# A change to a kernel

A Trainium2 kernel in Tile for eight cores. Each change is traced through the code before it is run; then its result is given, and at the end why.

## The inputs

From the reference program:

~~~python
D_MODEL = 1024
BATCH = 1
SEQ = 2048
DEPTH = 1
N_META = 16
D_MIX = D_MODEL
GLA_HEADS = 4
GLA_DK = D_MIX // 4 // GLA_HEADS
GLA_DV = D_MIX // 2 // GLA_HEADS
GLA_RANK = 16
GLA_TAU = 16.0
GLA_CHUNK = 64
GLA_PAD = GLA_CHUNK - N_META
SWA_HEADS = 8
SWA_KV_HEADS = 2
SWA_GROUP = SWA_HEADS // SWA_KV_HEADS
SWA_HD = D_MIX // 2 // SWA_HEADS
SWA_WINDOW = 128
SWA_BLOCK = 128
ROPE_DIM = SWA_HD // 4
ROPE_THETA = 500000.0
D_FF = 4 * D_MODEL
EPS = 1e-5
IN_SIZES = (GLA_HEADS * GLA_DK,
            GLA_HEADS * GLA_DK,
            GLA_HEADS * GLA_DV,
            GLA_HEADS * GLA_DV,
            GLA_RANK,
            SWA_HEADS * SWA_HD,
            SWA_KV_HEADS * SWA_HD,
            SWA_KV_HEADS * SWA_HD)
D_IN = sum(IN_SIZES)
kernel_name = "hybrid_gla_swa_sink_meta_layer"
_drawn_inputs = setup_float32
def setup_float32(seed: int = 0) -> dict:
    key = jax.random.key(0)
    ks = jax.random.split(key, 14)
    f32 = jnp.float32
    nrm = lambda k, shape, s: jax.random.normal(k, shape, f32) * s
    return {
        "x": nrm(ks[0], (BATCH, SEQ, D_MODEL), 1.0),
        "meta_tokens": nrm(ks[1], (N_META, D_MODEL), 1.0),
        "norm_mix_w": 1.0 + nrm(ks[2], (DEPTH, D_MODEL), 0.02),
        "w_in": nrm(ks[3], (DEPTH, D_MODEL, D_IN), D_MODEL ** -0.5),
        "w_gate_up": nrm(ks[4], (DEPTH, GLA_RANK, GLA_HEADS * GLA_DK), GLA_RANK ** -0.5),
        "b_gate": nrm(ks[5], (DEPTH, GLA_HEADS * GLA_DK), 0.1),
        "gla_norm_w": 1.0 + nrm(ks[6], (DEPTH, GLA_DV), 0.02),
        "sinks": nrm(ks[7], (DEPTH, SWA_HEADS), 1.0),
        "w_out": nrm(ks[8], (DEPTH, D_MIX, D_MODEL), D_MIX ** -0.5),
        "norm_ff_w": 1.0 + nrm(ks[9], (DEPTH, D_MODEL), 0.02),
        "w_ff1": nrm(ks[10], (DEPTH, D_MODEL, D_FF), D_MODEL ** -0.5),
        "w_ff2": nrm(ks[11], (DEPTH, D_FF, D_MODEL), D_FF ** -0.5),
        "final_norm_w": 1.0 + nrm(ks[12], (D_MODEL,), 0.02),
    }
def setup_float32(seed=0):
    import zlib
    import numpy as np
    out = dict(_drawn_inputs(seed))
    spreads = {}
    factors = {'norm_mix_w': 3.112,
     'b_gate': 2.82,
     'gla_norm_w': 6.356,
     'sinks': 64.0,
     'norm_ff_w': 10.108,
     'final_norm_w': 8.265}
    for name, (base, spread) in spreads.items():
        noise = np.random.default_rng([zlib.crc32(name.encode()), seed]).standard_normal(out[name].shape)
        drawn = base * np.exp(spread * noise) if base else spread * noise
        out[name] = __import__('jax').numpy.asarray(drawn.astype(out[name].dtype))
    for name, factor in factors.items():
        out[name] = (out[name] * factor).astype(out[name].dtype)
    return out
def setup_inputs():
    return {k: jnp.asarray(v).astype(jnp.bfloat16) for k, v in setup_float32(0).items()}
~~~

## The kernel

This version passes the check below. Parts that the changes do not touch are left out, as marked.

~~~python
import numpy as np
import ml_dtypes
import concourse.bass as bass
import concourse.tile as tile
from concourse import mybir
from concourse.libnrt import PhysicalAddress, get_dma_mask_from_physical, logical_to_physical_core_id
F32 = mybir.dt.float32
BF = mybir.dt.bfloat16
U16 = mybir.dt.uint16
ACT = mybir.ActivationFunctionType
ALU = mybir.AluOpType
AX = mybir.AxisListType
EPS = 1e-5
NEG = -1e30
GROUPS = [list(range(8))]
def input_shard_spec():
    return {}
def _consts():
    P = 128
    ar = np.arange(P)
    ident = np.eye(P)
    rot = np.zeros((P, P))
    for h in range(2):
        for d in range(8):
            rot[h * 64 + d + 8, h * 64 + d] = -1.0
            rot[h * 64 + d, h * 64 + d + 8] = 1.0
    e0 = np.zeros((P, P))
    e1 = np.zeros((P, P))
    for m in range(P):
        e0[m % 64, m] = 1.0
        e1[64 + m % 64, m] = 1.0
    rep = np.zeros((P, P))
    for h in range(8):
        for j in range(16):
            rep[j, h * 16 + j] = 1.0
    cmt = (ar[:, None] <= ar[None, :]).astype(float)
    tril = cmt.T.copy()
    vmm = np.zeros((P, 8))
    for h in range(8):
        vmm[h * 16:(h + 1) * 16, h] = 1.0
    parts = dict(cmt=cmt, rot=rot, e0=e0, e1=e1, rep=rep, tril=tril, vmm=vmm)
    offs, o = {}, 0
    for k, v in parts.items():
        offs[k] = (o, o + v.shape[1])
        o += v.shape[1]
    shared = np.concatenate(list(parts.values()), axis=1).astype(ml_dtypes.bfloat16)
    inv = 1.0 / (500000.0 ** (np.arange(0, 16, 2, dtype=np.float64) / 16))
    rope = np.zeros((8, P, 800))
    aux = np.zeros((8, P, 84), np.float32)
    for c in range(8):
        pos = np.concatenate([16 + 256 * c - 128 + np.arange(384), np.arange(16)]).astype(np.float64)
        ang = inv[:, None] * pos[None, :]
        cos = np.ones((64, 400))
# ... lines 54 to 56 left out
        rope[c] = np.concatenate([np.tile(cos, (2, 1)), np.tile(sin, (2, 1))], axis=1)
# ... lines 58 to 69 left out
def kernel(tc: tile.TileContext, ins: dict, outs: list) -> None:
# ... lines 71 to 77 left out
    NSH = shared_np.shape[1]
    x2 = ins["x"][0]
    w_in = ins["w_in"][0].rearrange("(k p) c -> p k c", p=128)
    w_out = ins["w_out"][0].rearrange("(k p) c -> p k c", p=128)
# ... lines 82 to 86 left out
    with ExitStack() as es:
        cp = es.enter_context(tc.tile_pool(name="cp", bufs=1))
        wk = es.enter_context(tc.tile_pool(name="wk", bufs=2))
        ps = es.enter_context(tc.tile_pool(name="ps", bufs=4, space=bass.MemoryType.PSUM))
        php = es.enter_context(tc.tile_pool(name="ph", bufs=1))
        wp = es.enter_context(tc.tile_pool(name="wp", bufs=1))
        dr = es.enter_context(tc.tile_pool(name="dr", bufs=1, space=bass.MemoryType.DRAM))
        def T(shape, dt=BF, name="t"):
            return cp.tile(shape, dt, name=name)
        def PH(off, shape, dt=BF, name="ph"):
            return php.tile(shape, dt, name=name, offset=off)
# ... lines 98 to 101 left out
        def W(shape, dt=BF, name="w", bufs=2):
            tag, bufs = tags.get(name, (name, bufs))
            return wk.tile(shape, dt, name=name, tag=tag, bufs=bufs)
        nb = dict(acc=2, tr=2, f=2, o=2)
        def PA(shape=(128, 512), dt=F32, name="pa", tag="acc"):
            return ps.tile(list(shape), dt, name=name, tag=tag, bufs=nb[tag])
        def PT(shape, dt=BF, name="pt", tag="tr"):
            return ps.tile(list(shape), dt, name=name, tag=tag, bufs=nb[tag])
        def PO(shape=(128, 512), dt=F32, name="po"):
            return ps.tile(list(shape), dt, name=name, tag="o", bufs=2)
        V, S, PE, G = nc.vector, nc.scalar, nc.tensor, nc.gpsimd
# ... lines 113 to 122 left out
        ident = T([128, 128], name="ident")
        nc.scalar.dma_start(out=ident[:], in_=ident_d[:, :])
        vec = T([32, 128], name="vec")
        vec2 = T([32, 128], name="vec2")
        wgu = T([128, 256], name="wgu")
# ... lines 128 to 136 left out
        def C(k):
            a, b = offs[k]
            return sh[:, a:b]
        wg = {}
        sizes = dict(b=(1536, 2064), a=(0, 512), d=(512, 1024), c=(2064, 2320), e=(1024, 1536))
        o = 0
        woff = {}
        for k, (lo, hi) in sizes.items():
            woff[k] = o
            o += 8 * (hi - lo) * 2
        hpid = (pid * 256 + 1920) % 2048
        rope = T([128, 800], name="rope")
        aux = T([128, 84], F32, name="aux")
        for k, (lo, hi) in sizes.items():
            t = wp.tile([128, 8, hi - lo], BF, name="win_" + k, offset=woff[k])
# ... lines 152 to 154 left out
            else:
                nc.sync.dma_start(out=t[:], in_=w_in[:, :, lo:hi])
            wg[k] = t
            if k == "d":
                nc.sync.dma_start(out=xhm[:, 0, :], in_=x2[bass.ds(hpid, 128), :])
                nc.sync.dma_start(out=aux[:], in_=aux_d[bass.ds(pid, 1)].rearrange("o p f -> (o p) f"))
                nc.sync.dma_start(out=rope[:], in_=rope_d[bass.ds(pid, 1)].rearrange("o p f -> (o p) f"))
            if k == "c":
                nc.sync.dma_start(out=sh[:], in_=shared_d[:, :])
                t, lo, hi = wb_late
                nc.sync.dma_start(out=t[:, :, 128:], in_=w_in[:, :, lo + 128:hi])
                snk = T([128, 8], name="snk")
                nc.sync.dma_start(out=snk[:], in_=ins["sinks"][0].partition_broadcast(128))
        wo = wp.tile([128, 8, 1024], BF, name="wo", offset=69888)
        for i in range(2):
            nc.sync.dma_start(out=wo[:, :, i * 512:(i + 1) * 512], in_=w_out[:, :, i * 512:(i + 1) * 512])
        fnw = T([128, 1024], name="fnw")
        w1t = []
        held = []
        for i in range(8):
            t = wp.tile([128, 8, 512], BF, name=f"w1_{i}", offset=37120 + i * 8192 if i < 4 else (i - 4) * 8192)
            d = nc.sync.dma_start(out=t[:], in_=w1[:, :, i * 512:(i + 1) * 512])
            w1t.append(t)
            if i:
                held.append(d.ins)
        held.append(nc.sync.dma_start(out=fnw[:], in_=ins["final_norm_w"][:].partition_broadcast(128)).ins)
        w2off = [86272, 90368, 32768] + [69888 + j * 4096 for j in range(4)] + [37120 + j * 4096 for j in range(8)] + [0]
        w2t = []
        for i in range(16):
            t = wp.tile([128, 2, 1024], BF, name=f"w2_{i}", offset=w2off[i])
# ... lines 185 to 187 left out
        d0 = T([128, 2, 272], name="d0")
# ... lines 189 to 194 left out
        G.memset(bdm[64:128, 128:256], 1.0)
        epst = T([128, 1], F32, name="epst")
        V.memset(epst[:], EPS)
        onet = T([128, 1], F32, name="onet")
        V.memset(onet[:], 1.0)
        def cols(v, name):
            pv_ = PT([128, 32])
            PE.transpose(pv_[:], v[:], ident[0:32, 0:32])
            t = T([128, 32], F32, name=name)
            V.tensor_copy(out=t[:], in_=pv_[:])
            return t
        vecT = cols(vec, "vecT")
        nwc, bg = vecT[:, 0:8], vecT[:, 8:10]
        def rstd_of(ss, n, dim, name, rows=128):
            l = W([128, n], F32, name=name + "l")
            S.activation(out=l[0:rows], in_=ss, func=ACT.Ln, scale=1.0 / dim, bias=epst[0:rows])
            r = W([128, n], F32, name=name + "r")
            S.activation(out=r[0:rows], in_=l[0:rows], func=ACT.Exp, scale=-0.5)
            return r
        def evac_scaled(dst, src, col):
            V.tensor_tensor(out=dst[:, 0:4], in0=src[:, 0:4, :], in1=col[:, 0:4, None].to_broadcast([128, 4, 128]), op=ALU.mult)
            for k in range(4, 8):
                S.activation(out=dst[:, k], in_=src[:, k, :], func=ACT.Copy, scale=col[:, k:k + 1])
        uT = PH(0, [128, 8, 512], name="uT")
        G.memset(uT[:, :, 400:512], 0.0)
        def load_norm(s):
            rows = 16 if s == 3 else 128
            sq = W([128, 1024], BF, name="sq")
            ss = W([128, 1], F32, name="ss")
            xs = (xhm[:, 0], xo[:, 0], xo[:, 1], xhm[0:16, 1])[s]
            if s >= 2:
                S.activation(out=sq[0:rows], in_=xs, func=ACT.Square, accum_out=ss[0:rows])
            else:
                V.scalar_tensor_tensor(out=sq[:], in0=xs, scalar=1.0, in1=xs, op0=ALU.mult, op1=ALU.mult, accum_out=ss[:])
            r = rstd_of(ss[0:rows], 1, 1024, "rx", rows)
            xn = W([128, 1024], BF, name="xn")
            V.tensor_scalar(out=xn[0:rows], in0=xs, scalar1=r[0:rows], scalar2=None, op0=ALU.mult)
            pt = PT([128, 8, rows], tag=("tr", "tr", "f", "o")[s])
            for k in range(8):
                PE.transpose(pt[:, k, :], xn[0:rows, k * 128:(k + 1) * 128], ident[0:rows, 0:rows])
            if s == 3:
                V.tensor_tensor(out=uT[:, :, 384:400], in0=pt[:], in1=nwc[:, :, None].to_broadcast([128, 8, 16]), op=ALU.mult)
            else:
                evac_scaled(uT[:, :, s * 128:(s + 1) * 128], pt, nwc)
        for s in (3, 1, 2):
            load_norm(s)
        def projT(w, c0, lo, hi, dst):
            for k in range(8):
                PE.matmul(dst, lhsT=w[:, k, c0:c0 + 128], rhs=uT[:, k, lo:hi], start=(k == 0), stop=(k == 7))
        def projN(w, c0, n, slot, dst):
            for k in range(8):
                PE.matmul(dst, lhsT=uT[:, k, slot * 128:(slot + 1) * 128], rhs=w[:, k, c0:c0 + n], start=(k == 0), stop=(k == 7))
        s16 = 1.0 / 16.0
        pl = PA([128, 272])
        projT(wg["b"], 0, 128, 400, pl[:])
        glr = T([128, 272], name="glr")
        S.copy(out=glr[:], in_=pl[:])
        zmin = PH(8192, [128, 2, 272], F32, name="zmin")
        zabs = PH(10368, [128, 2, 272], F32, name="zabs")
        for p in range(2):
            pz = PA([128, 272], tag=("f", "o")[p])
            PE.matmul(pz[:], lhsT=wgu[:, p * 128:(p + 1) * 128], rhs=glr[:], start=True, stop=True)
            S.activation(out=zabs[:, p, :], in_=pz[:], func=ACT.Abs, bias=bg[:, p:p + 1])
            V.tensor_scalar(out=zmin[:, p, :], in0=pz[:], scalar1=bg[:, p:p + 1], scalar2=0.0, op0=ALU.add, op1=ALU.min)
        S.activation(out=zabs[:], in_=zabs[:], func=ACT.Exp, scale=-1.0)
        S.activation(out=zabs[:], in_=zabs[:], func=ACT.Ln, bias=onet[:])
        V.tensor_tensor(out=zmin[:], in0=zmin[:], in1=zabs[:], op=ALU.subtract)
        B = T([128, 2, 272], F32, name="B")
        V.tensor_tensor_scan(out=B[:].rearrange("p a b -> p (a b)"), data0=d0[:].rearrange("p a b -> p (a b)"), data1=zmin[:].rearrange("p a b -> p (a b)"), initial=0.0, op0=ALU.mult, op1=ALU.add)
        Bo = B[:, :, 0:256]
        B4 = Bo.rearrange("p a (g c) -> p a g c", c=64)
        B2 = Bo.rearrange("p a (g c) -> p a g c", c=128)
        kT = T([128, 2, 272], name="kT")
        for p in range(2):
            pk = PA([128, 272], tag=("acc", "f")[p])
            projT(wg["a"], 256 + p * 128, 128, 400, pk[:])
            S.copy(out=kT[:, p, :], in_=pk[:])
        vt = T([128, 3, 512], name="vt")
        for i, slot in enumerate((1, 2, 3)):
            pv = PA(tag=("o", "acc", "f")[i])
            projN(wg["d"], 0, 512, slot, pv[:])
            (V.tensor_copy if i == 1 else S.copy)(out=vt[:, i, :], in_=pv[:])
        load_norm(0)
        vecT2 = cols(vec2, "vecT2")
        nfc, gnc = vecT2[:, 0:8], vecT2[:, 8:9]
        cos, sin = rope[:, 0:400], rope[:, 400:800]
        kd = PH(34912, [128, 2, 384], name="kd")
        G.memset(kd[:, :, 272:384], 0.0)
        kbd = T([128, 2, 2, 400], name="kbd")
        G.memset(kbd[:], 0.0)
        qbd = PH(32864, [128, 2, 4, 2, 64], name="qbd")
        G.memset(qbd[:], 0.0)
        bend = T([128, 2, 3], F32, name="bend")
        Ed = PH(20992, [128, 2, 272], BF, name="Ed")
        ebl = T([128, 2, 2], F32, name="ebl")
# ... lines 290 to 292 left out
        Sm = T([128, 2, 128], name="Sm")
        gath = PH(28672, [128, 8, 260], name="gath")
        def states():
            V.tensor_scalar(out=bend[:, :, 0:2], in0=B2[:, :, :, 127], scalar1=s16, scalar2=None, op0=ALU.mult)
            V.tensor_scalar(out=bend[:, :, 2:3], in0=B[:, :, 271:272], scalar1=s16, scalar2=None, op0=ALU.mult)
            ptk = PT([128, 6, 128])
            for p in range(2):
                for i, (lo, hi) in enumerate(((0, 128), (128, 256), (256, 272))):
                    S.activation(out=Ed[:, p, lo:hi], in_=B[:, p, lo:hi], func=ACT.Exp, scale=-s16, bias=bend[:, p, i:i + 1])
                V.tensor_tensor(out=kd[:, p, 0:272], in0=kT[:, p, :], in1=Ed[:, p, :], op=ALU.mult)
                for i in range(3):
                    PE.transpose(ptk[:, p * 3 + i, :], kd[:, p, i * 128:(i + 1) * 128], ident[:])
            S.activation(out=ebl[:], in_=bend[:, :, 0:2], func=ACT.Exp)
            yield
            gt32 = W([128, 2], F32, name="gt32")
            V.tensor_tensor(out=gt32[:], in0=B2[:, :, 0, 127], in1=B2[:, :, 1, 127], op=ALU.add)
            V.tensor_copy(out=pay[:, 256:258], in_=gt32[:])
            V.tensor_tensor(out=pay[:, 258:260], in0=gt32[:], in1=pay[:, 256:258], op=ALU.subtract)
            V.tensor_copy(out=kdn[:, 0:3], in_=ptk[:, 0:3])
            S.copy(out=kdn[:, 3:6], in_=ptk[:, 3:6])
# ... lines 313 to 330 left out
            for d in held:
                tc.add_manual_dep(d, last.ins.name, mybir.DependencyInfo(mybir.DependencyClass.Sync, mybir.DependencyReason.DATA), reason="exchange first")
            yield
            with tc.collective(replica_groups=GROUPS, shared_outs=[gath[:]], sems=1) as cc:
                (recv,) = cc.sems
                inc = cc.remote_dma_broadcast_einops(gath[:], pay[:], remote_sem=recv, repeat="R p f -> S p R f")
                cc.wait_inc(recv, inc, acquire=[gath[:]])
            pm_ = PA()
            for p in range(2):
                PE.matmul(pm_[:, p * 256:(p + 1) * 256], lhsT=kdn[:, p * 3 + 2, :], rhs=vt[:, 2, p * 256:(p + 1) * 256], start=True, stop=True)
            for h in range(2):
                r0, r1 = h * 64, h * 64 + 64
                S.copy(out=Sm[r0:r1], in_=pm_[r0:r1, :].rearrange("p (a c) -> p a c", a=2)[:, :, h * 128:(h + 1) * 128])
        kraw = T([128, 400], name="kraw")
        kr = T([128, 400], name="kr")
        sv = T([128, 4, 128], name="sv")
        dv = T([128, 2, 128], name="dv")
        def swa_kv():
            pk = PA([128, 400], tag="f")
            projT(wg["c"], 0, 0, 400, pk[:])
            S.copy(out=kraw[:], in_=pk[:])
            yield
            pv = PA([128, 4, 128], tag="o")
            for s_ in range(4):
                projN(wg["c"], 128, 128, s_, pv[:, s_, :])
            S.copy(out=sv[:], in_=pv[:])
            G.tensor_tensor(out=dv[:], in0=sv[:, 1:3, :], in1=sv[:, 0:2, :], op=ALU.subtract)
            yield
            prk = PA([128, 400], tag="f")
            PE.matmul(prk[:], lhsT=C("rot"), rhs=kraw[:], start=True, stop=True)
            t1 = W([128, 400], BF, name="kt1", bufs=1)
            V.tensor_tensor(out=t1[:], in0=prk[:], in1=sin, op=ALU.mult)
            G.tensor_tensor(out=kr[:], in0=kraw[:], in1=cos, op=ALU.mult)
            V.tensor_tensor(out=kr[:], in0=kr[:], in1=t1[:], op=ALU.add)
            yield
            for g in range(2):
                pe_ = PA([128, 400], tag=("o", "f")[g])
                PE.matmul(pe_[:], lhsT=C("e0") if g == 0 else C("e1"), rhs=kr[:], start=True, stop=True)
                V.tensor_copy(out=kbd[0:64, g, 0, :], in_=pe_[0:64, :])
                S.copy(out=kbd[64:128, g, 1, :], in_=pe_[64:128, :])
        qT = T([128, 2, 2, 128], name="qT")
        qr = T([128, 2, 4, 128], name="qr")
        def q_task(b):
            lo, hi = 128 + b * 128, 256 + b * 128
            pq = PA([128, 4, 128], tag=("f", "o")[b])
            for i in range(4):
                projT(wg["b"], 16 + i * 128, lo, hi, pq[:, i, :])
            yield
            qraw = W([128, 4, 128], BF, name="qraw")
            S.activation(out=qraw[:], in_=pq[:], func=ACT.Copy, scale=0.125)
            yield
            pq2 = PA([128, 2, 128], tag="o")
            for p in range(2):
                projT(wg["a"], p * 128, lo, hi, pq2[:, p, :])
            yield
            S.activation(out=qT[:, b], in_=pq2[:], func=ACT.Copy, scale=0.125)
            yield
            prq = PA([128, 4, 128], tag=("f", "o")[b])
            PE.matmul(prq[:], lhsT=C("rot"), rhs=qraw[:], start=True, stop=True)
            t2 = W([128, 4, 128], BF, name="qt2")
            G.tensor_tensor(out=t2[:], in0=qraw[:], in1=cos[:, None, lo:hi].to_broadcast([128, 4, 128]), op=ALU.mult)
            yield
            t1 = W([128, 4, 128], BF, name="qt1")
            V.tensor_tensor(out=t1[:], in0=prq[:], in1=sin[:, None, lo:hi].to_broadcast([128, 4, 128]), op=ALU.mult)
            V.tensor_tensor(out=qr[:, b], in0=t1[:], in1=t2[:], op=ALU.add)
        vbd = T([128, 8, 64], name="vbd")
        def meta_v():
            vmm = C("vmm")
            pvm = PA([128, 128], tag="f")
            PE.matmul(pvm[:], lhsT=C("rep"), rhs=sv[:, 3, :], start=True, stop=True)
            for g in range(2):
                V.tensor_tensor(
                    out=vbd[:, g * 4:(g + 1) * 4, :],
                    in0=pvm[:, None, g * 64:(g + 1) * 64].to_broadcast([128, 4, 64]),
                    in1=vmm[:, g * 4:(g + 1) * 4, None].to_broadcast([128, 4, 64]),
                    op=ALU.mult,
                )
            yield
# ... lines 409 to 415 left out
        cmt = C("cmt")
        ats = [None, None]
        def decays():
            V.tensor_tensor(out=Dm[:], in0=B4, in1=B4[:, :, :, 31:32].to_broadcast([128, 2, 4, 64]), op=ALU.subtract)
            cmd = W([128, 2, 2], F32, name="cmd")
            B22 = Bo.rearrange("p a (g i c) -> p a g i c", i=2, c=64)
            V.tensor_tensor(out=cmd[:], in0=B22[:, :, :, 1, 31], in1=B22[:, :, :, 0, 31], op=ALU.subtract)
            yield
            cm = T([128, 2, 2], F32, name="cm")
            S.activation(out=cm[:], in_=cmd[:], func=ACT.Exp, scale=s16)
            S.activation(out=Ek[:], in_=Dm[:], func=ACT.Exp, scale=-s16)
            S.activation(out=Eq[:], in_=Dm[:], func=ACT.Exp, scale=s16)
            S.activation(out=Eb[:], in_=Bo, func=ACT.Exp, scale=s16)
            yield
            kT4 = kT[:, :, 0:256].rearrange("p a (g c) -> p a g c", c=64)
            V.tensor_tensor(out=kk[:].rearrange("p a b h c -> p a (b h) c"), in0=kT4, in1=Ek[:], op=ALU.mult)
            for p in range(2):
                V.tensor_tensor(out=kk1[:, p, :, 0:64], in0=kk[:, p, :, 0, :], in1=cm[:, p, :, None].to_broadcast([128, 2, 64]), op=ALU.mult)
                G.tensor_copy(out=kk1[:, p, :, 64:128], in_=kk[:, p, :, 1, :])
        def intra(b):
            qTb = qT[:, b].rearrange("p a (g c) -> p a g c", c=64)
            for h in range(2):
                r0, r1 = h * 64, h * 64 + 64
                V.tensor_tensor(out=qbd[r0:r1, :, 2 * b:2 * b + 2, h, :], in0=qTb[r0:r1], in1=Eq[r0:r1, :, 2 * b:2 * b + 2], op=ALU.mult)
            V.tensor_tensor(out=q2[:, :, b * 128:(b + 1) * 128], in0=qT[:, b], in1=Eb[:, :, b * 128:(b + 1) * 128], op=ALU.mult)
            yield
            pa = PA([128, 4, 128], tag="o")
            for p in range(2):
                for i in range(2):
                    lhs = kk[:, p, b, :, :].rearrange("p h c -> p (h c)") if i == 0 else kk1[:, p, b, :]
                    PE.matmul(pa[:, 2 * p:2 * p + 2, i * 64:(i + 1) * 64], lhsT=lhs, rhs=qbd[:, p, b * 2 + i, :, :], start=True, stop=True)
            yield
            at = W([128, 4, 128], BF, name="at")
            ats[b] = at
            V.tensor_tensor(out=at[:], in0=pa[:], in1=cmt[:, None, :].to_broadcast([128, 4, 128]), op=ALU.mult)
        gates = [None, None]
        def out_gate(b):
            pr = PA(tag="f")
            projN(wg["e"], 0, 512, 1 + b, pr[:])
            yield
            e = W([128, 512], F32, name="sige")
            V.tensor_scalar(out=e[:], in0=pr[:], scalar1=-40.0, scalar2=None, op0=ALU.max)
            yield
            S.activation(out=e[:], in_=e[:], func=ACT.Exp, scale=-1.0)
            S.activation(out=e[:], in_=e[:], func=ACT.Ln, bias=onet[:])
            S.activation(out=e[:], in_=e[:], func=ACT.Exp, scale=-1.0)
            yield
            gates[b] = gt = T([128, 4, 128], name=f"gate{b}")
            V.tensor_tensor(out=gt[:].rearrange("p h c -> p (h c)"), in0=pr[:], in1=e[:], op=ALU.mult)
        tril = C("tril").bitcast(U16)
        oT = [T([128, 8, 128], name=f"oT{b}") for b in range(2)]
        def swa(b):
# ... lines 468 to 495 left out
            def exps(g):
                ptp[g] = PT([128, 4, 128])
                for h in range(4):
                    S.activation(out=pr[:, 4 * g + h, :], in_=sc[g][:, h, :], func=ACT.Exp, bias=nm[g][:, h:h + 1], accum_out=den[:, 4 * g + h:4 * g + h + 1])
                    PE.transpose(ptp[g][:, h, :], pr[:, 4 * g + h, 0:128], ident[:])
            def probsT(g):
                hs = slice(4 * g, 4 * g + 4)
                S.copy(out=pts[:, hs], in_=ptp[g][:])
                V.tensor_tensor(out=ptc[:, hs], in0=ptp[g][:], in1=cmt[:, None, :].to_broadcast([128, 4, 128]), op=ALU.mult)
# ... lines 505 to 583 left out
        def gla(b):
            st = Sin if b == 0 else Sb1
            po = PA(tag="o")
            for h in range(4):
                PE.matmul(po[:, h * 128:(h + 1) * 128], lhsT=ats[b][:, h, :], rhs=vt[:, b, h * 128:(h + 1) * 128], start=(h == 0), stop=False, skip_group_check=True)
            for p in range(2):
                PE.matmul(po[:, p * 256:(p + 1) * 256], lhsT=q2[:, p, b * 128:(b + 1) * 128], rhs=st[:, p, :], start=False, stop=(p == 1), skip_group_check=True)
            yield
            ss = W([128, 4], F32, name="gss")
            for h in range(4):
                sq = W([128, 128], BF, name="gsq")
                S.activation(out=sq[:], in_=po[:, h * 128:(h + 1) * 128], func=ACT.Square, accum_out=ss[:, h:h + 1])
            r = rstd_of(ss[:], 4, 128, "rg")
            yield
            og = W([128, 4, 128], BF, name="og")
            for h in range(4):
                V.scalar_tensor_tensor(out=og[:, h, :], in0=po[:, h * 128:(h + 1) * 128], scalar=r[:, h:h + 1], in1=gates[b][:, h, :], op0=ALU.mult, op1=ALU.mult)
            pto = PT([128, 4, 128])
            for i in range(4):
                PE.transpose(pto[:, i, :], og[:, i, :], ident[:])
            yield
            S.activation(out=oT[b][:, 0:4, :], in_=pto[:], func=ACT.Copy, scale=gnc)
        hres = [PH(28672 + b * 4096, [128, 1024], F32, name=f"hres{b}") for b in range(2)]
        fT = [PH(24576 + b * 2048, [128, 8, 128], name=f"fT{b}") for b in range(2)]
        def mix_out(b):
            ss = W([128, 2], F32, name="hss")
            ph = [PA(tag=("f", "acc")[b]) for _ in range(2)]
            def part(n, k0):
                for k in range(k0, k0 + 4):
                    PE.matmul(ph[n][:], lhsT=oT[b][:, k, :], rhs=wo[:, k, n * 512:(n + 1) * 512], start=(k == 0), stop=(k == 7))
            part(0, 0)
            part(1, 0)
            yield
            for n in range(2):
                part(n, 4)
                V.tensor_tensor(out=hres[b][:, n * 512:(n + 1) * 512], in0=ph[n][:], in1=xo[:, b, n * 512:(n + 1) * 512], op=ALU.add)
                sq = W([128, 512], BF, name="hsq")
                S.activation(out=sq[:], in_=hres[b][:, n * 512:(n + 1) * 512], func=ACT.Square, accum_out=ss[:, n:n + 1])
            yield
            st = W([128, 1], F32, name="hst")
            V.tensor_tensor(out=st[:], in0=ss[:, 0:1], in1=ss[:, 1:2], op=ALU.add)
            r = rstd_of(st[:], 1, 1024, "rh")
            fn = W([128, 1024], BF, name="fn")
            pt = PT([128, 8, 128])
            for n in range(2):
                V.tensor_scalar(out=fn[:, n * 512:(n + 1) * 512], in0=hres[b][:, n * 512:(n + 1) * 512], scalar1=r[:], scalar2=None, op0=ALU.mult)
                for k in range(4 * n, 4 * n + 4):
                    PE.transpose(pt[:, k, :], fn[:, k * 128:(k + 1) * 128], ident[:])
            evac_scaled(fT[b], pt, nfc)
        tasks = dict(st=states(), kv=swa_kv(), q0=q_task(0), q1=q_task(1), mv=meta_v(), de=decays(), i0=intra(0), i1=intra(1), g0=out_gate(0), g1=out_gate(1),
                     s0=swa(0), s1=swa(1), inc=incoming(), l0=gla(0), l1=gla(1), m0=mix_out(0), m1=mix_out(1))
        hT = [PH(b * 8192, [128, 32, 128], name=f"hT{b}") for b in range(2)]
        def ff1(b):
            for n4 in range(8):
                pf = PA([128, 4, 128], tag="f")
                for i in range(4):
                    for k in range(8):
                        PE.matmul(pf[:, i, :], lhsT=w1t[n4][:, k, i * 128:(i + 1) * 128], rhs=fT[b][:, k, :], start=(k == 0), stop=(k == 7))
                rl = PH(16384 + (n4 % 2) * 2048, [128, 4, 128], F32, name=f"rl{b}_{n4}")
                S.activation(out=rl[:], in_=pf[:], func=ACT.Relu)
                V.tensor_tensor(out=hT[b][:, n4 * 4:n4 * 4 + 4, :], in0=rl[:], in1=rl[:], op=ALU.mult)
                yield
        tasks["f0"] = ff1(0)
        tasks["f1"] = ff1(1)
        SCRIPT = """
            st st kv st de st kv st kv de de q0 q0 kv q0 q0 q0 q0 mv s0 i0 s0 i0 i0 s0 g0 s0 g1 s0 inc s0
            g0 g1 s0 g0 s0 g1 inc inc inc inc g0 g1 l0 q1 s0 l0 q1 s0 l0 q1 l0 inc q1 m0 q1 m0 q1 i1
            s1 m0 s1 i1 f0 s1 i1 f0 l1 s1 f0 s1 l1 f0 s1 f0 s1 l1 f0 s1 l1 f0 s1 s1 f0 m1 m1 m1
        """ + "f1 " * 8
        with tc.manual_schedule(engines={mybir.EngineType.PE, mybir.EngineType.Activation, mybir.EngineType.DVE}):
            for name in SCRIPT.split():
                next(tasks[name], None)
            for t_ in tasks.values():
                for _ in t_:
                    raise AssertionError("a task is not finished by SCRIPT")
        engs = [mybir.EngineType.Pool, mybir.EngineType.SP]
        rows = out[0].rearrange("(r s p) d -> r s p d", s=2, p=128)
        rv = [wp.tile([128, 7, 1024], BF, name=f"rv{b}", offset=4096 + b * 14336) for b in range(2)]
        with tc.collective(replica_groups=GROUPS, shared_outs=[rv[0][:], rv[1][:]], sems=8) as cc:
            for b in range(2):
# ... lines 664 to 672 left out
                for n, k in order:
                    lo, hi = cuts[n]
                    PE.matmul(yps[n][:, 0:hi - lo], lhsT=hT[b][:, k, :], rhs=w2t[k // 2][:, k % 2, lo:hi], start=(k == 0), stop=(k == 31))
                ss = W([128, 4], F32, name="yss")
                for n, (lo, hi) in enumerate(cuts):
                    V.tensor_tensor(out=hres[b][:, lo:hi], in0=yps[n][:, 0:hi - lo], in1=hres[b][:, lo:hi], op=ALU.add)
                    sq = W([128, 512], BF, name="hsq")
                    S.activation(out=sq[:, 0:hi - lo], in_=hres[b][:, lo:hi], func=ACT.Square, accum_out=ss[:, n:n + 1])
                    V.tensor_tensor(out=hres[b][:, lo:hi], in0=hres[b][:, lo:hi], in1=fnw[:, lo:hi], op=ALU.mult)
                    if n:
                        V.tensor_tensor(out=ss[:, n:n + 1], in0=ss[:, n - 1:n], in1=ss[:, n:n + 1], op=ALU.add)
                r = rstd_of(ss[:, len(cuts) - 1:len(cuts)], 1, 1024, "rh")
                V.tensor_scalar(out=y[:, 0:640], in0=hres[b][:, 0:640], scalar1=r[:], scalar2=None, op0=ALU.mult)
                S.activation(out=y[:, 640:1024], in_=hres[b][:, 640:1024], func=ACT.Copy, scale=r[:])
                for arm in tc.SwitchCoreId(engs):
                    me, lg0 = arm.logical % 8, arm.logical - arm.logical % 8
# ... lines 689 to 713 left out
~~~

## The check

Each version is built for the chip and then run in the instruction-level simulator with its race detector on. The run must end, and the outputs must be finite and agree with the reference within bounds. A version can fail by a data race, a semaphore race, a deadlock, NaN or inf, wrong values, a read of memory that it has not written, or a refusal by the build. The simulator fills memory that was never written with NaN and refuses most reads of bytes that still belong to an earlier tile. Tile gives a tile its slot at its first write; tiles of one tag take their slots in the order in which the code first writes them, while other ready work may be reordered; a deadlock over slots is found when the kernel is built.

## Change 1, to the kernel above

~~~diff
--- before.py
+++ after.py
@@ -24,11 +24,7 @@
         for d in range(8):
             rot[h * 64 + d + 8, h * 64 + d] = -1.0
             rot[h * 64 + d, h * 64 + d + 8] = 1.0
-    e0 = np.zeros((P, P))
-    e1 = np.zeros((P, P))
-    for m in range(P):
-        e0[m % 64, m] = 1.0
-        e1[64 + m % 64, m] = 1.0
+    swap = np.roll(np.eye(P), 64, axis=1)
     rep = np.zeros((P, P))
     for h in range(8):
         for j in range(16):
@@ -38,7 +34,7 @@
     vmm = np.zeros((P, 8))
     for h in range(8):
         vmm[h * 16:(h + 1) * 16, h] = 1.0
-    parts = dict(cmt=cmt, rot=rot, e0=e0, e1=e1, rep=rep, tril=tril, vmm=vmm)
+    parts = dict(cmt=cmt, rot=rot, swap=swap, rep=rep, tril=tril, vmm=vmm)
     offs, o = {}, 0
     for k, v in parts.items():
         offs[k] = (o, o + v.shape[1])
@@ -139,6 +135,7 @@
             return sh[:, a:b]
         wg = {}
         sizes = dict(b=(1536, 2064), a=(0, 512), d=(512, 1024), c=(2064, 2320), e=(1024, 1536))
+        held = []
         o = 0
         woff = {}
         for k, (lo, hi) in sizes.items():
@@ -158,25 +155,25 @@
             if k == "d":
                 nc.sync.dma_start(out=xhm[:, 0, :], in_=x2[bass.ds(hpid, 128), :])
                 nc.sync.dma_start(out=aux[:], in_=aux_d[bass.ds(pid, 1)].rearrange("o p f -> (o p) f"))
+                t, lo, hi = wb_late
+                nc.sync.dma_start(out=t[:, :, 128:], in_=w_in[:, :, lo + 128:hi])
                 nc.sync.dma_start(out=rope[:], in_=rope_d[bass.ds(pid, 1)].rearrange("o p f -> (o p) f"))
             if k == "c":
                 nc.sync.dma_start(out=sh[:], in_=shared_d[:, :])
-                t, lo, hi = wb_late
-                nc.sync.dma_start(out=t[:, :, 128:], in_=w_in[:, :, lo + 128:hi])
                 snk = T([128, 8], name="snk")
                 nc.sync.dma_start(out=snk[:], in_=ins["sinks"][0].partition_broadcast(128))
         wo = wp.tile([128, 8, 1024], BF, name="wo", offset=69888)
         for i in range(2):
-            nc.sync.dma_start(out=wo[:, :, i * 512:(i + 1) * 512], in_=w_out[:, :, i * 512:(i + 1) * 512])
+            d = nc.sync.dma_start(out=wo[:, :, i * 512:(i + 1) * 512], in_=w_out[:, :, i * 512:(i + 1) * 512])
+            if i:
+                held.append(d.ins)
         fnw = T([128, 1024], name="fnw")
         w1t = []
-        held = []
         for i in range(8):
             t = wp.tile([128, 8, 512], BF, name=f"w1_{i}", offset=37120 + i * 8192 if i < 4 else (i - 4) * 8192)
             d = nc.sync.dma_start(out=t[:], in_=w1[:, :, i * 512:(i + 1) * 512])
             w1t.append(t)
-            if i:
-                held.append(d.ins)
+            held.append(d.ins)
         held.append(nc.sync.dma_start(out=fnw[:], in_=ins["final_norm_w"][:].partition_broadcast(128)).ins)
         w2off = [86272, 90368, 32768] + [69888 + j * 4096 for j in range(4)] + [37120 + j * 4096 for j in range(8)] + [0]
         w2t = []
@@ -197,6 +194,8 @@
         V.memset(epst[:], EPS)
         onet = T([128, 1], F32, name="onet")
         V.memset(onet[:], 1.0)
+        pwc = T([128, 1], F32, name="pwc")
+        G.memset(pwc[:], -1.0)
         def cols(v, name):
             pv_ = PT([128, 32])
             PE.transpose(pv_[:], v[:], ident[0:32, 0:32])
@@ -204,40 +203,42 @@
             V.tensor_copy(out=t[:], in_=pv_[:])
             return t
         vecT = cols(vec, "vecT")
+        vecT2 = cols(vec2, "vecT2")
         nwc, bg = vecT[:, 0:8], vecT[:, 8:10]
-        def rstd_of(ss, n, dim, name, rows=128):
+        nfc, gnc = vecT2[:, 0:8], vecT2[:, 8:9]
+        def rstd_of(ms, n, name, rows=128):
             l = W([128, n], F32, name=name + "l")
-            S.activation(out=l[0:rows], in_=ss, func=ACT.Ln, scale=1.0 / dim, bias=epst[0:rows])
+            S.activation(out=l[0:rows], in_=ms, func=ACT.Ln, bias=epst[0:rows])
             r = W([128, n], F32, name=name + "r")
             S.activation(out=r[0:rows], in_=l[0:rows], func=ACT.Exp, scale=-0.5)
             return r
-        def evac_scaled(dst, src, col):
-            V.tensor_tensor(out=dst[:, 0:4], in0=src[:, 0:4, :], in1=col[:, 0:4, None].to_broadcast([128, 4, 128]), op=ALU.mult)
-            for k in range(4, 8):
-                S.activation(out=dst[:, k], in_=src[:, k, :], func=ACT.Copy, scale=col[:, k:k + 1])
+        def transposed(dst, src, rows, col, tgs):
+            cut = 5
+            pt = [PT([128, cut, rows], tag=tgs[0]), PT([128, 8 - cut, rows], tag=tgs[1])]
+            for k in range(8):
+                PE.transpose(pt[k >= cut][:, k % cut, :], src[0:rows, k * 128:(k + 1) * 128], ident[0:rows, 0:rows])
+            yield
+            V.tensor_tensor(out=dst[:, 0:cut], in0=pt[0][:], in1=col[:, 0:cut, None].to_broadcast([128, cut, rows]), op=ALU.mult)
+            for k in range(cut, 8):
+                S.activation(out=dst[:, k], in_=pt[1][:, k - cut, :], func=ACT.Copy, scale=col[:, k:k + 1])
         uT = PH(0, [128, 8, 512], name="uT")
         G.memset(uT[:, :, 400:512], 0.0)
         def load_norm(s):
             rows = 16 if s == 3 else 128
-            sq = W([128, 1024], BF, name="sq")
-            ss = W([128, 1], F32, name="ss")
+            sq = W([128, 1024], BF, name="sq", bufs=2)
+            ss = W([128, 1], F32, name="ss", bufs=4)
             xs = (xhm[:, 0], xo[:, 0], xo[:, 1], xhm[0:16, 1])[s]
-            if s >= 2:
-                S.activation(out=sq[0:rows], in_=xs, func=ACT.Square, accum_out=ss[0:rows])
+            if s in (1, 3):
+                S.activation(out=sq[0:rows], in_=xs, func=ACT.Square, scale=1 / 32, accum_out=ss[0:rows])
             else:
-                V.scalar_tensor_tensor(out=sq[:], in0=xs, scalar=1.0, in1=xs, op0=ALU.mult, op1=ALU.mult, accum_out=ss[:])
-            r = rstd_of(ss[0:rows], 1, 1024, "rx", rows)
+                V.scalar_tensor_tensor(out=sq[:], in0=xs, scalar=1 / 1024, in1=xs, op0=ALU.mult, op1=ALU.mult, accum_out=ss[:])
+            yield
+            r = rstd_of(ss[0:rows], 1, "rx", rows)
+            yield
             xn = W([128, 1024], BF, name="xn")
             V.tensor_scalar(out=xn[0:rows], in0=xs, scalar1=r[0:rows], scalar2=None, op0=ALU.mult)
-            pt = PT([128, 8, rows], tag=("tr", "tr", "f", "o")[s])
-            for k in range(8):
-                PE.transpose(pt[:, k, :], xn[0:rows, k * 128:(k + 1) * 128], ident[0:rows, 0:rows])
-            if s == 3:
-                V.tensor_tensor(out=uT[:, :, 384:400], in0=pt[:], in1=nwc[:, :, None].to_broadcast([128, 8, 16]), op=ALU.mult)
-            else:
-                evac_scaled(uT[:, :, s * 128:(s + 1) * 128], pt, nwc)
-        for s in (3, 1, 2):
-            load_norm(s)
+            dst = uT[:, :, s * 128:s * 128 + rows]
+            yield from transposed(dst, xn, rows, nwc, (("tr", "tr"), ("acc", "tr"), ("o", "f"), ("acc", "tr"))[s])
         def projT(w, c0, lo, hi, dst):
             for k in range(8):
                 PE.matmul(dst, lhsT=w[:, k, c0:c0 + 128], rhs=uT[:, k, lo:hi], start=(k == 0), stop=(k == 7))
@@ -245,38 +246,45 @@
             for k in range(8):
                 PE.matmul(dst, lhsT=uT[:, k, slot * 128:(slot + 1) * 128], rhs=w[:, k, c0:c0 + n], start=(k == 0), stop=(k == 7))
         s16 = 1.0 / 16.0
-        pl = PA([128, 272])
-        projT(wg["b"], 0, 128, 400, pl[:])
         glr = T([128, 272], name="glr")
-        S.copy(out=glr[:], in_=pl[:])
         zmin = PH(8192, [128, 2, 272], F32, name="zmin")
         zabs = PH(10368, [128, 2, 272], F32, name="zabs")
-        for p in range(2):
-            pz = PA([128, 272], tag=("f", "o")[p])
-            PE.matmul(pz[:], lhsT=wgu[:, p * 128:(p + 1) * 128], rhs=glr[:], start=True, stop=True)
-            S.activation(out=zabs[:, p, :], in_=pz[:], func=ACT.Abs, bias=bg[:, p:p + 1])
-            V.tensor_scalar(out=zmin[:, p, :], in0=pz[:], scalar1=bg[:, p:p + 1], scalar2=0.0, op0=ALU.add, op1=ALU.min)
-        S.activation(out=zabs[:], in_=zabs[:], func=ACT.Exp, scale=-1.0)
-        S.activation(out=zabs[:], in_=zabs[:], func=ACT.Ln, bias=onet[:])
-        V.tensor_tensor(out=zmin[:], in0=zmin[:], in1=zabs[:], op=ALU.subtract)
         B = T([128, 2, 272], F32, name="B")
-        V.tensor_tensor_scan(out=B[:].rearrange("p a b -> p (a b)"), data0=d0[:].rearrange("p a b -> p (a b)"), data1=zmin[:].rearrange("p a b -> p (a b)"), initial=0.0, op0=ALU.mult, op1=ALU.add)
+        def gates_task():
+            pl = PA([128, 272])
+            projT(wg["b"], 0, 128, 400, pl[:])
+            S.copy(out=glr[:], in_=pl[:])
+            yield
+            pz = [PA([128, 272], tag=("f", "o")[p]) for p in range(2)]
+            for p in range(2):
+                PE.matmul(pz[p][:], lhsT=wgu[:, p * 128:(p + 1) * 128], rhs=glr[:], start=True, stop=True)
+                S.activation(out=zabs[:, p, :], in_=pz[p][:], func=ACT.Abs, bias=bg[:, p:p + 1])
+            S.activation(out=zabs[:], in_=zabs[:], func=ACT.Exp, scale=-1.0)
+            S.activation(out=zabs[:], in_=zabs[:], func=ACT.Ln, bias=onet[:])
+            for p in range(2):
+                V.tensor_scalar(out=zmin[:, p, :], in0=pz[p][:], scalar1=bg[:, p:p + 1], scalar2=0.0, op0=ALU.add, op1=ALU.min)
+            yield
+            V.tensor_tensor(out=zmin[:], in0=zmin[:], in1=zabs[:], op=ALU.subtract)
+            V.tensor_tensor_scan(out=B[:].rearrange("p a b -> p (a b)"), data0=d0[:].rearrange("p a b -> p (a b)"), data1=zmin[:].rearrange("p a b -> p (a b)"), initial=0.0, op0=ALU.mult, op1=ALU.add)
         Bo = B[:, :, 0:256]
         B4 = Bo.rearrange("p a (g c) -> p a g c", c=64)
         B2 = Bo.rearrange("p a (g c) -> p a g c", c=128)
         kT = T([128, 2, 272], name="kT")
-        for p in range(2):
-            pk = PA([128, 272], tag=("acc", "f")[p])
-            projT(wg["a"], 256 + p * 128, 128, 400, pk[:])
-            S.copy(out=kT[:, p, :], in_=pk[:])
         vt = T([128, 3, 512], name="vt")
-        for i, slot in enumerate((1, 2, 3)):
-            pv = PA(tag=("o", "acc", "f")[i])
-            projN(wg["d"], 0, 512, slot, pv[:])
-            (V.tensor_copy if i == 1 else S.copy)(out=vt[:, i, :], in_=pv[:])
-        load_norm(0)
-        vecT2 = cols(vec2, "vecT2")
-        nfc, gnc = vecT2[:, 0:8], vecT2[:, 8:9]
+        def gk_task():
+            for p in range(2):
+                pk = PA([128, 272], tag=("acc", "f")[p])
+                projT(wg["a"], 256 + p * 128, 128, 400, pk[:])
+                yield
+                V.tensor_copy(out=kT[:, p, :], in_=pk[:])
+                yield
+        def gv_task():
+            for i, slot in enumerate((1, 2, 3)):
+                pv = PA(tag=("o", "acc", "f")[i])
+                projN(wg["d"], 0, 512, slot, pv[:])
+                yield
+                (V.tensor_copy if i == 1 else S.copy)(out=vt[:, i, :], in_=pv[:])
+                yield
         cos, sin = rope[:, 0:400], rope[:, 400:800]
         kd = PH(34912, [128, 2, 384], name="kd")
         G.memset(kd[:, :, 272:384], 0.0)
@@ -295,14 +303,16 @@
         def states():
             V.tensor_scalar(out=bend[:, :, 0:2], in0=B2[:, :, :, 127], scalar1=s16, scalar2=None, op0=ALU.mult)
             V.tensor_scalar(out=bend[:, :, 2:3], in0=B[:, :, 271:272], scalar1=s16, scalar2=None, op0=ALU.mult)
-            ptk = PT([128, 6, 128])
             for p in range(2):
                 for i, (lo, hi) in enumerate(((0, 128), (128, 256), (256, 272))):
                     S.activation(out=Ed[:, p, lo:hi], in_=B[:, p, lo:hi], func=ACT.Exp, scale=-s16, bias=bend[:, p, i:i + 1])
+            S.activation(out=ebl[:], in_=bend[:, :, 0:2], func=ACT.Exp)
+            yield
+            ptk = PT([128, 6, 128])
+            for p in range(2):
                 V.tensor_tensor(out=kd[:, p, 0:272], in0=kT[:, p, :], in1=Ed[:, p, :], op=ALU.mult)
                 for i in range(3):
                     PE.transpose(ptk[:, p * 3 + i, :], kd[:, p, i * 128:(i + 1) * 128], ident[:])
-            S.activation(out=ebl[:], in_=bend[:, :, 0:2], func=ACT.Exp)
             yield
             gt32 = W([128, 2], F32, name="gt32")
             V.tensor_tensor(out=gt32[:], in0=B2[:, :, 0, 127], in1=B2[:, :, 1, 127], op=ALU.add)
@@ -345,29 +355,33 @@
         kr = T([128, 400], name="kr")
         sv = T([128, 4, 128], name="sv")
         dv = T([128, 2, 128], name="dv")
-        def swa_kv():
+        def swa_k():
             pk = PA([128, 400], tag="f")
             projT(wg["c"], 0, 0, 400, pk[:])
             S.copy(out=kraw[:], in_=pk[:])
-            yield
-            pv = PA([128, 4, 128], tag="o")
-            for s_ in range(4):
-                projN(wg["c"], 128, 128, s_, pv[:, s_, :])
-            S.copy(out=sv[:], in_=pv[:])
-            G.tensor_tensor(out=dv[:], in0=sv[:, 1:3, :], in1=sv[:, 0:2, :], op=ALU.subtract)
+            G.tensor_tensor(out=kr[:], in0=kraw[:], in1=cos, op=ALU.mult)
             yield
             prk = PA([128, 400], tag="f")
             PE.matmul(prk[:], lhsT=C("rot"), rhs=kraw[:], start=True, stop=True)
             t1 = W([128, 400], BF, name="kt1", bufs=1)
             V.tensor_tensor(out=t1[:], in0=prk[:], in1=sin, op=ALU.mult)
-            G.tensor_tensor(out=kr[:], in0=kraw[:], in1=cos, op=ALU.mult)
             V.tensor_tensor(out=kr[:], in0=kr[:], in1=t1[:], op=ALU.add)
             yield
+            psw = PA([128, 400], tag="f")
+            PE.matmul(psw[:], lhsT=C("swap"), rhs=kr[:], start=True, stop=True)
             for g in range(2):
-                pe_ = PA([128, 400], tag=("o", "f")[g])
-                PE.matmul(pe_[:], lhsT=C("e0") if g == 0 else C("e1"), rhs=kr[:], start=True, stop=True)
-                V.tensor_copy(out=kbd[0:64, g, 0, :], in_=pe_[0:64, :])
-                S.copy(out=kbd[64:128, g, 1, :], in_=pe_[64:128, :])
+                G.tensor_copy(out=kbd[g * 64:g * 64 + 64, g, g, :], in_=kr[g * 64:g * 64 + 64, :])
+            S.copy(out=kbd[64:128, 0, 1, :], in_=psw[64:128, :])
+            V.tensor_copy(out=kbd[0:64, 1, 0, :], in_=psw[0:64, :])
+        def swa_v():
+            pv = PA([128, 4, 128], tag="o")
+            for s_ in range(4):
+                projN(wg["c"], 128, 128, s_, pv[:, s_, :])
+                if s_ == 1:
+                    yield
+            yield
+            S.copy(out=sv[:], in_=pv[:])
+            G.tensor_tensor(out=dv[:], in0=sv[:, 1:3, :], in1=sv[:, 0:2, :], op=ALU.subtract)
         qT = T([128, 2, 2, 128], name="qT")
         qr = T([128, 2, 4, 128], name="qr")
         def q_task(b):
@@ -375,7 +389,8 @@
             pq = PA([128, 4, 128], tag=("f", "o")[b])
             for i in range(4):
                 projT(wg["b"], 16 + i * 128, lo, hi, pq[:, i, :])
-            yield
+                if i == 1:
+                    yield
             qraw = W([128, 4, 128], BF, name="qraw")
             S.activation(out=qraw[:], in_=pq[:], func=ACT.Copy, scale=0.125)
             yield
@@ -456,12 +471,12 @@
             e = W([128, 512], F32, name="sige")
             V.tensor_scalar(out=e[:], in0=pr[:], scalar1=-40.0, scalar2=None, op0=ALU.max)
             yield
-            S.activation(out=e[:], in_=e[:], func=ACT.Exp, scale=-1.0)
-            S.activation(out=e[:], in_=e[:], func=ACT.Ln, bias=onet[:])
-            S.activation(out=e[:], in_=e[:], func=ACT.Exp, scale=-1.0)
-            yield
+            t = PH(24576 + b * 2048, [128, 512], F32, name=f"sigt{b}")
+            S.activation(out=t[:], in_=e[:], func=ACT.Exp, scale=-1.0)
+            G.tensor_scalar(out=t[:], in0=t[:], scalar1=1.0, scalar2=None, op0=ALU.add)
+            G.tensor_tensor(out=t[:], in0=t[:], in1=pwc[:, 0:1].to_broadcast([128, 512]), op=ALU.pow)
             gates[b] = gt = T([128, 4, 128], name=f"gate{b}")
-            V.tensor_tensor(out=gt[:].rearrange("p h c -> p (h c)"), in0=pr[:], in1=e[:], op=ALU.mult)
+            G.tensor_tensor(out=gt[:].rearrange("p h c -> p (h c)"), in0=e[:], in1=t[:], op=ALU.mult)
         tril = C("tril").bitcast(U16)
         oT = [T([128, 8, 128], name=f"oT{b}") for b in range(2)]
         def swa(b):
@@ -592,8 +607,8 @@
             ss = W([128, 4], F32, name="gss")
             for h in range(4):
                 sq = W([128, 128], BF, name="gsq")
-                S.activation(out=sq[:], in_=po[:, h * 128:(h + 1) * 128], func=ACT.Square, accum_out=ss[:, h:h + 1])
-            r = rstd_of(ss[:], 4, 128, "rg")
+                S.activation(out=sq[:], in_=po[:, h * 128:(h + 1) * 128], func=ACT.Square, scale=128 ** -0.5, accum_out=ss[:, h:h + 1])
+            r = rstd_of(ss[:], 4, "rg")
             yield
             og = W([128, 4, 128], BF, name="og")
             for h in range(4):
@@ -618,19 +633,16 @@
                 part(n, 4)
                 V.tensor_tensor(out=hres[b][:, n * 512:(n + 1) * 512], in0=ph[n][:], in1=xo[:, b, n * 512:(n + 1) * 512], op=ALU.add)
                 sq = W([128, 512], BF, name="hsq")
-                S.activation(out=sq[:], in_=hres[b][:, n * 512:(n + 1) * 512], func=ACT.Square, accum_out=ss[:, n:n + 1])
+                S.activation(out=sq[:], in_=hres[b][:, n * 512:(n + 1) * 512], func=ACT.Square, scale=1 / 32, accum_out=ss[:, n:n + 1])
             yield
             st = W([128, 1], F32, name="hst")
             V.tensor_tensor(out=st[:], in0=ss[:, 0:1], in1=ss[:, 1:2], op=ALU.add)
-            r = rstd_of(st[:], 1, 1024, "rh")
+            r = rstd_of(st[:], 1, "rh")
             fn = W([128, 1024], BF, name="fn")
-            pt = PT([128, 8, 128])
             for n in range(2):
                 V.tensor_scalar(out=fn[:, n * 512:(n + 1) * 512], in0=hres[b][:, n * 512:(n + 1) * 512], scalar1=r[:], scalar2=None, op0=ALU.mult)
-                for k in range(4 * n, 4 * n + 4):
-                    PE.transpose(pt[:, k, :], fn[:, k * 128:(k + 1) * 128], ident[:])
-            evac_scaled(fT[b], pt, nfc)
-        tasks = dict(st=states(), kv=swa_kv(), q0=q_task(0), q1=q_task(1), mv=meta_v(), de=decays(), i0=intra(0), i1=intra(1), g0=out_gate(0), g1=out_gate(1),
+            yield from transposed(fT[b], fn, 128, nfc, ("tr", "tr"))
+        tasks = dict(x0=load_norm(0), x1=load_norm(1), x2=load_norm(2), x3=load_norm(3), ga=gates_task(), gk=gk_task(), gv=gv_task(), st=states(), kv=swa_k(), sv=swa_v(), q0=q_task(0), q1=q_task(1), mv=meta_v(), de=decays(), i0=intra(0), i1=intra(1), g0=out_gate(0), g1=out_gate(1),
                      s0=swa(0), s1=swa(1), inc=incoming(), l0=gla(0), l1=gla(1), m0=mix_out(0), m1=mix_out(1))
         hT = [PH(b * 8192, [128, 32, 128], name=f"hT{b}") for b in range(2)]
         def ff1(b):
@@ -646,16 +658,19 @@
         tasks["f0"] = ff1(0)
         tasks["f1"] = ff1(1)
         SCRIPT = """
-            st st kv st de st kv st kv de de q0 q0 kv q0 q0 q0 q0 mv s0 i0 s0 i0 i0 s0 g0 s0 g1 s0 inc s0
-            g0 g1 s0 g0 s0 g1 inc inc inc inc g0 g1 l0 q1 s0 l0 q1 s0 l0 q1 l0 inc q1 m0 q1 m0 q1 i1
-            s1 m0 s1 i1 f0 s1 i1 f0 l1 s1 f0 s1 l1 f0 s1 f0 s1 l1 f0 s1 l1 f0 s1 s1 f0 m1 m1 m1
+            x3 x1 x2 x1 x1 x3 x3 x2 x1 x2 x3 x2
+            ga ga gk gk gk gk x0 gv ga x0 gv gv st x0 gv gv st gv q0 st x0 st q0 kv st st
+            q0 q0 q0 kv sv q0 kv sv sv de de s0 mv de
+            i0 s0 s0 i0 g0 s0 s0 i0 inc g0 s0 g0 s0 s0 g1 inc s0 inc inc inc l0 s0 inc s0 l0 l0 l0 m0
+            q1 q1 m0 q1 q1 g1 g1 q1 m0 q1 i1
+            m0 s1 s1 i1 f0 s1 i1 f0 s1 l1 f0 s1 l1 f0 s1 f0 s1 l1 f0 s1 l1 f0 s1 s1 f0 m1 m1 m1 m1
         """ + "f1 " * 8
         with tc.manual_schedule(engines={mybir.EngineType.PE, mybir.EngineType.Activation, mybir.EngineType.DVE}):
             for name in SCRIPT.split():
                 next(tasks[name], None)
-            for t_ in tasks.values():
+            for name, t_ in tasks.items():
                 for _ in t_:
-                    raise AssertionError("a task is not finished by SCRIPT")
+                    raise AssertionError(name)
         engs = [mybir.EngineType.Pool, mybir.EngineType.SP]
         rows = out[0].rearrange("(r s p) d -> r s p d", s=2, p=128)
         rv = [wp.tile([128, 7, 1024], BF, name=f"rv{b}", offset=4096 + b * 14336) for b in range(2)]
@@ -677,11 +692,11 @@
                 for n, (lo, hi) in enumerate(cuts):
                     V.tensor_tensor(out=hres[b][:, lo:hi], in0=yps[n][:, 0:hi - lo], in1=hres[b][:, lo:hi], op=ALU.add)
                     sq = W([128, 512], BF, name="hsq")
-                    S.activation(out=sq[:, 0:hi - lo], in_=hres[b][:, lo:hi], func=ACT.Square, accum_out=ss[:, n:n + 1])
+                    S.activation(out=sq[:, 0:hi - lo], in_=hres[b][:, lo:hi], func=ACT.Square, scale=1 / 32, accum_out=ss[:, n:n + 1])
                     V.tensor_tensor(out=hres[b][:, lo:hi], in0=hres[b][:, lo:hi], in1=fnw[:, lo:hi], op=ALU.mult)
                     if n:
                         V.tensor_tensor(out=ss[:, n:n + 1], in0=ss[:, n - 1:n], in1=ss[:, n:n + 1], op=ALU.add)
-                r = rstd_of(ss[:, len(cuts) - 1:len(cuts)], 1, 1024, "rh")
+                r = rstd_of(ss[:, len(cuts) - 1:len(cuts)], 1, "rh")
                 V.tensor_scalar(out=y[:, 0:640], in0=hres[b][:, 0:640], scalar1=r[:], scalar2=None, op0=ALU.mult)
                 S.activation(out=y[:, 640:1024], in_=hres[b][:, 640:1024], func=ACT.Copy, scale=r[:])
                 for arm in tc.SwitchCoreId(engs):
~~~

### Trace

1. The hunks, in order.
   - Constants: `e0` and `e1` become one `swap`, and `parts` shrinks by 128 columns.
   - Loads: the `wb_late` load moves to `k == "d"`. `held` now starts earlier and gains the second half of `wo` and `w1_0`.
   - `pwc` is a new [128,1] F32 tile. `vecT2` is made early through tag `tr`.
   - `rstd_of` loses its scale, and the squares carry 1/32, 1/1024 or 128**-0.5 instead.
   - `evac_scaled` becomes the generator `transposed`, with two PSUM tiles of 5 and 3 blocks.
   - `load_norm`, the gates, kT and vt become tasks. `states` gets one more yield and takes `ptk` later.
   - `swa_kv` is split into `swa_k` and `swa_v`. `q_task` moves a yield.
   - `out_gate` uses `PH(24576 + b * 2048)` and Pool arithmetic.
   - `mix_out` ends in `transposed`. `SCRIPT` is rewritten.

2. Does `swap` fill `kbd` as before? `np.roll(np.eye(P), 64, axis=1)` has a 1 at [k, (k+64)%128], so `psw[64:128]` is kr[0:64] and `psw[0:64]` is kr[64:128]. `kbd[64:128, 0, 1]` and `kbd[0:64, 1, 0]` receive those. The two direct copies fill `kbd[0:64, 0, 0]` and `kbd[64:128, 1, 1]`. All four blocks match the old ones. `kr` and `kbd` are in SBUF, so the Pool copies are legal. Part of `_consts` is left out, but the printed lines take offsets from `parts`.

3. Do the norms keep their scale? Square with 1/32 sums x²/1024, and the STT multiplies x by 1/1024 and by x. For gla, (128**-0.5)² = 1/128. `mix_out` and the final norm both use 1/32. Every caller of the new `rstd_of` passes a mean, so this closes.

4. Is `transposed` indexed correctly? With `cut = 5`, k = 0..4 go to pt[0] blocks 0..4, and k = 5, 6, 7 go to pt[1] blocks 0, 1, 2. The evacuation reads `k - cut` = 0, 1, 2. For s = 3, `dst` is columns 384:400 with 16 rows, as before. Indices close.

5. Is the gate legal and finite? `e` is at least -40, so exp(-e) is at most about 2.4e17. Adding 1 and taking power -1 stays finite. Pool reads `e`, `t` and `pwc`, all in SBUF, and never `pr`. `pwc` is written by `G.memset` before use. The `sigt` ranges are 24576..26624 and 26624..28672, the same bytes as `fT0` and `fT1`, which are written later by m0 and m1. Tiles placed by the left-out lines 290-292 and 409-415 cannot be checked. The Trainium skill does not say whether Pool has pow.

6. Do the yield counts fit `SCRIPT`? x0..x3 need 4 nexts each and get 4. `ga` needs 3 and gets 3. `gk` gets 4, and its fifth resume would only end it, so the check loop does not raise. `gv` gets 6. `q0` and `q1` get 6, g0 and g1 3, `sv` 3, m0 and m1 4. `st` went from 5 to 6, matching its extra yield. The inner yields of `incoming` and `swa` are left out.

7. PSUM slots in the first script line: `tr`, `acc`, `f` and `o` have 2 slots each.
   - x1(3) takes acc and tr, then x3(3) takes acc and tr, so both `tr` slots are full.
   - x1(4) evacuates its pair, x2(3) takes o and f, then x3(4) and x2(4) evacuate theirs.
   - No third `tr` tile is first written in between. When `xn` for x2 is written, x1's transposes are already issued. `rxr` for x2 reuses x1's slot, whose reader came in x1(3).
   
   This line closes with `tr` empty.

8. The second script line, numbered by task: ga1 ga2 gk1 gk2 gk3 gk4 x0(1) gv1 ga3 x0(2) gv2 gv3 st1 x0(3) gv4 gv5 st2 gv6 q0(1) st3 x0(4) st4. For s = 0 the tag entry is `("tr", "tr")`. So x0(3) runs `PT([128, cut, rows], tag=tgs[0])` and `PT([128, 8 - cut, rows], tag=tgs[1])`, and its eight transposes fill both `tr` slots. The evacuation sits after the yield, in x0(4).

9. What else wants `tr` before x0(4)? In st2, `ptk = PT([128, 6, 128])` has the default tag `tr`, and its first write is `PE.transpose(ptk[:, p * 3 + i, :], ...)`. This is the third live `tr` tile against `tr=2`. It needs the slot of x0's pt[0], whose last reader is the DVE `V.tensor_tensor(out=dst[:, 0:cut], in0=pt[0][:], ...)` of x0(4). Taking pt[1]'s slot would instead need the ACT copies of x0(4).

10. Could those evacuations still run first? They depend only on x0's transposes and `vecT`, so the data allows it. The queues do not. st3 precedes x0(4) and contains `V.tensor_copy(out=kdn[:, 0:3], in_=ptk[:, 0:3])` and `S.copy(out=kdn[:, 3:6], in_=ptk[:, 3:6])`. Both read `ptk`. PE, Activation and DVE are all named in `tc.manual_schedule(...)`, so their order is the order of the script, and the Trainium skill's PSUM page says the ScalarE and VectorE queues are strict FIFO.

11. The cycle: the ptk transpose (PE, st2) waits for release of an x0 slot. That release waits for the x0(4) evacuation on DVE or ACT. Each of those stands behind its st3 copy of `ptk`, and both copies wait for the ptk transposes. Either choice of slot gives the same cycle.

12. Was the st numbering affected by the left-out part of `states`? The yields before the `kdn` copies are all printed: one after `ebl`, one after the transposes. The copies therefore belong to st3, before any left-out line. The count of x0 is equally printed: square, rstd, transposes, evacuation. Before the change, `load_norm(0)` ran whole before `states`, and its evacuation preceded `ptk`.

13. Remaining places, briefly. The extra `held` loads are `wo`'s second half and `w1_0`, first read in m0 and f0, after the exchange tasks. `wb_late` now lands earlier than before, ahead of q0. `psw` takes an `f` slot after `prk` is read by `V.tensor_tensor`. None of these shows a fault.

14. Weighing: the arithmetic and indices of the changed parts hold. The Pool pow operand and the hidden PH offsets leave a small chance of another refusal. The slot cycle on `tr` is met on every schedule that keeps the scripted order, and slot deadlocks are found while the kernel is built. The forecast is a deadlock between x0's two `tr` tiles and `ptk`.

Verdict before the run: it deadlocks (chance of passing: 4 in 100).

### Result

The version deadlocked.

~~~text
concourse.bass_interp.DeadlockException: Deadlock detected!
Tile pt_461 (needed by I-463, InstMatmult from kernel.py::315) is waiting for a slot of tag 'tr' of pool 'ps' (bufs=2); all of that tag's slots are held by pt_441, pt_442.
If the tiles on a line above must be live at the same time, raise bufs= for their tag or give some of them another tag.
Core 0, ins I-171, InstDMACopy from kernel.py::167 deadlocked waiting for instruction I-537, InstTensorScalarPtr from kernel.py::333 to complete in instruction I-171
Core 0, ins I-174, InstDMACopy from kernel.py::174 deadlocked waiting for instruction I-537, InstTensorScalarPtr from kernel.py::333 to complete in instruction I-174
Core 0, ins I-176, InstDMACopy from kernel.py::174 deadlocked waiting for instruction I-537, InstTensorScalarPtr from kernel.py::333 to complete in instruction I-176
Core 0, ins I-189, InstDMACopy from kernel.py::177 deadl
~~~

## Trying a fix

Steps 8 to 11 found it: `pt_441` and `pt_442` are the two `tr` tiles of `x0`'s third turn, `pt_461` is `ptk`, and `I-463` at line 315 is its transpose. The `I-537` lines are held loads waiting behind it; the message is cut.

~~~diff
--- before.py
+++ after.py
@@ -660,5 +660,5 @@
         SCRIPT = """
             x3 x1 x2 x1 x1 x3 x3 x2 x1 x2 x3 x2
-            ga ga gk gk gk gk x0 gv ga x0 gv gv st x0 gv gv st gv q0 st x0 st q0 kv st st
+            ga ga gk gk gk gk x0 gv ga x0 gv gv st x0 gv gv x0 st gv q0 st st q0 kv st st
             q0 q0 q0 kv sv q0 kv sv sv de de s0 mv de
             i0 s0 s0 i0 g0 s0 s0 i0 inc g0 s0 g0 s0 s0 g1 inc s0 inc inc inc l0 s0 inc s0 l0 l0 l0 m0
~~~

With `x0`'s fourth turn before the second `st`, both `tr` tiles are read before `ptk` is first written, and those reads need nothing from `states`. All turn counts stay the same, and `kv` still follows `x0`. The two later pairs in `m0` and `m1` meet no other `tr` tile. Risks remain in what the deadlock hid: Pool `pow`, `sigt` over unprinted tiles, and slots in `swa`, whose first turn now precedes `mv`. Chance of passing: 72 in 100.

The patched version deadlocked.

~~~text
concourse.bass_interp.DeadlockException: Deadlock detected!
Tile w1_4_181 (needed by I-182, InstDMACopy from kernel.py::174) is waiting for a slot of tag 'offset=0 bytes=8192 bufs=1 align_bytes=32' of pool 'wp' (bufs=1); live tiles on the bytes of that tag's free slots: win_b_152.
Tile w1_5_183 (needed by I-184, InstDMACopy from kernel.py::174) is waiting for a slot of tag 'offset=8192 bytes=8192 bufs=1 align_bytes=32' of pool 'wp' (bufs=1); live tiles on the bytes of that tag's free slots: win_a_154, win_b_152.
Tile w1_6_185 (needed by I-186, InstDMACopy from kernel.py::174) is waiting for a slot of tag 'offset=16384 bytes=8192 bufs=1 align_bytes=32' of pool 'wp' (bufs=1); live tiles on the bytes of that tag's free slots: win_a_154.
[cut]
~~~

### A second try, on top of the first

The first fault is gone: neither `ptk` nor tag `tr` is named. Another that it hid now shows. `w1_4` to `w1_6` wait for `win_b` and `win_a`, which the `q1` projections still have to read, so the PE stops earlier; the message is cut before any PSUM tile. In `SCRIPT`, `g1`'s first turn writes `pr`, tag `f`, and only its second turn reads it. Between them `m0`'s first turn writes two `f` tiles, `ph[0]` and `ph[1]`, where `nb` gives two slots. The second needs `pr`'s slot, freed by the DVE maximum of `g1`'s second turn. That stands behind `m0`'s second-turn DVE add, which needs both tiles' matmuls. The rewritten `SCRIPT` set this off. `pr` must not be live across that turn; starting `g1` after `m0`'s second turn holds nothing longer.

~~~diff
--- before.py
+++ after.py
@@ -662,6 +662,6 @@
             ga ga gk gk gk gk x0 gv ga x0 gv gv st x0 gv gv x0 st gv q0 st st q0 kv st st
             q0 q0 q0 kv sv q0 kv sv sv de de s0 mv de
-            i0 s0 s0 i0 g0 s0 s0 i0 inc g0 s0 g0 s0 s0 g1 inc s0 inc inc inc l0 s0 inc s0 l0 l0 l0 m0
-            q1 q1 m0 q1 q1 g1 g1 q1 m0 q1 i1
+            i0 s0 s0 i0 g0 s0 s0 i0 inc g0 s0 g0 s0 s0 inc s0 inc inc inc l0 s0 inc s0 l0 l0 l0 m0
+            q1 q1 m0 q1 q1 g1 g1 g1 q1 m0 q1 i1
             m0 s1 s1 i1 f0 s1 i1 f0 s1 l1 f0 s1 l1 f0 s1 f0 s1 l1 f0 s1 l1 f0 s1 s1 f0 m1 m1 m1 m1
         """ + "f1 " * 8
~~~

`m0`'s second turn reads both `ph` tiles before `pr` is written, and `pr` is read one turn later, so `f` closes. `g1` keeps three turns, and its reads of `uT` and `win_e` still precede `f0`. What remains is unprinted: `sigt0` and `sigt1` may lie over tiles that `i1` still reads, `swa` and `incoming` may meet other slots, and the Pool `pow` is untried. These keep the odds near even. Chance of passing: 60 in 100.

The patched version passed the check.

The pass confirms that the two script moves cure both cycles; it was not run on a chip. The Pool arithmetic, the Pool product and the tags stay. `x0`'s evacuation no longer overlaps `ptk`'s transposes, and `g1`'s projection no longer runs ahead of `m0`. The last cause's "holds nothing longer" is false: `g1` now reads `uT` and `win_e` later, after `q1`'s fourth turn. No other place shows a fault.

## Why change 1 failed

The deciding rule is that a third tile on a tag with two slots deadlocks when every reader that could free a slot must itself wait for the new tile's first write. For `tr`, each such reader stands, on its own queue, behind an instruction that reads the new tile. This follows from `nb`, `tc.manual_schedule` and, for `tr`, the first message. Before the change `load_norm(0)` ran whole ahead of `states`, and `g1` ended before `m0` began. The second cycle follows the same rule on `f`: `pr` and two `ph` tiles for two slots. The printed part of its message names no `f` tile, so this cycle is read from the code, and the pass with only `g1` moved bears it out.

On a chip. The build stops while the instructions are being ordered, so no program exists and nothing reaches a chip.

The trace in hindsight. The forecast of a deadlock on `tr` was right, and steps 8 to 12 decided it. The trace missed the fault behind it: step 6 counted the `g1` and `m0` calls, but no step tested their `f` slots. The first try left that cycle, and its run deadlocked; with `g1` also moved, the patched version passed. For this check, the pass settles step 5's doubts about `pow` on Pool and the unprinted PH offsets. What steps 5 and 6 could not see in left-out lines held no further fault that the check found.

To carry over. When a helper becomes a generator with a yield between PSUM writes and their readers, or the script is reordered around such a yield, list the live tiles of each tag at every script step. For each tile beyond `bufs`, check that a reader that frees a slot waits, neither through its own queue nor through its inputs, for anything at or behind the new tile's first write, and continue to the end of the script after the first such cycle.
